# Scalar-engine work order between the first layer norm and the router, and early activation-table switches around the expert loop

A Trainium2 kernel in raw Bass, reviewed for correctness before it was run.

## The reference

~~~python
import math
import jax
import jax.numpy as jnp
from jax import lax
import numpy as np
D_MODEL = 1024
BATCH = 1
SEQ = 256
DEPTH = 2
D_MIX = D_MODEL
ML_HEADS = 4
ML_DH = 64
ML_W = ML_HEADS * ML_DH
ML_CHUNK = 64
SSM_HEADS = 4
SSM_P = 64
SSM_W = SSM_HEADS * SSM_P
SSM_GROUPS = 2
SSM_N = 64
SSM_CONV = 4
SSM_CONV_DIM = SSM_W + 2 * SSM_GROUPS * SSM_N
SSM_CHUNK = 64
AT_HEADS = 4
AT_DH = 64
AT_W = AT_HEADS * AT_DH
DILATED = ((128, 1), (512, 4), (2048, 16))
ROPE_THETA = 10000.0
GLA_HEADS = 4
GLA_DK = 32
GLA_DV = 64
GLA_W = GLA_HEADS * GLA_DV
GLA_GATE_RANK = 16
GLA_TAU = 16.0
GLA_CHUNK = 64
N_EXPERTS = 64
TOP_K = 8
N_GROUPS = 8
TOPK_GROUPS = 4
D_EXPERT = 256
D_SHARED = 256
ROUTED_SCALE = 2.5
MOE_BLOCK = 128
ALPHA = (2 * DEPTH) ** 0.25
BETA = (8 * DEPTH) ** -0.25
LN_EPS = 1e-5
IN_SIZES = (ML_W, ML_W, ML_W, ML_W, ML_HEADS, ML_HEADS,
            SSM_W, SSM_CONV_DIM, SSM_HEADS,
            AT_W, AT_W, AT_W,
            GLA_HEADS * GLA_DK, GLA_HEADS * GLA_DK, GLA_W, GLA_W, GLA_GATE_RANK)
D_IN = sum(IN_SIZES)
kernel_name = 'hybrid_mlstm_ssd_dilated_gla_moe'
def layer_norm(x, g, b):
    xf = x.astype(jnp.float32)
    mu = xf.mean(-1, keepdims=True)
    var = jnp.mean(jnp.square(xf - mu), -1, keepdims=True)
    y = (xf - mu) * lax.rsqrt(var + LN_EPS) * g.astype(jnp.float32) + b.astype(jnp.float32)
    return y.astype(x.dtype)
def head_norm(x, w, center):
    if center:
        x = x - x.mean(-1, keepdims=True)
    x = x * lax.rsqrt(jnp.mean(x * x, -1, keepdims=True) + LN_EPS)
    return x.reshape(*x.shape[:-2], -1) * w
def to_chunks(t, L):
    B, H, S = t.shape[:3]
    return jnp.moveaxis(t.reshape(B, H, S // L, L, *t.shape[3:]), 2, 0)
def from_chunks(t):
    nc, B, H, L = t.shape[:4]
    return jnp.moveaxis(t, 0, 2).reshape(B, H, nc * L, *t.shape[4:])
def mlstm_chunked(q, k, v, li, lf):
    B, H, S, dh = q.shape
    L = ML_CHUNK
    k = k * dh ** -0.5
    causal = jnp.tril(jnp.ones((L, L), bool))
    def step(carry, inp):
        C, n, m = carry
        qc, kc, vc, lic, lfc = inp
        b = jnp.cumsum(lfc, -1)
        log_d = jnp.where(causal, b[..., :, None] - b[..., None, :] + lic[..., None, :], -jnp.inf)
        log_inter = b + m[..., None]
        m_t = jnp.maximum(log_inter, log_d.max(-1))
        w_inter = jnp.exp(log_inter - m_t)
        s = jnp.einsum('bhtd,bhsd->bhts', qc, kc) * jnp.exp(log_d - m_t[..., None])
        num = jnp.einsum('bhts,bhsv->bhtv', s, vc) + w_inter[..., None] * jnp.einsum('bhtd,bhdv->bhtv', qc, C)
        den = s.sum(-1) + w_inter * jnp.einsum('bhtd,bhd->bht', qc, n)
        h = num / jnp.maximum(jnp.abs(den), jnp.exp(-m_t))[..., None]
        b_last = b[..., -1]
        log_s = b_last[..., None] - b + lic
        m_new = jnp.maximum(b_last + m, log_s.max(-1))
        w_s = jnp.exp(log_s - m_new[..., None])
        w_c = jnp.exp(b_last + m - m_new)
        kw = kc * w_s[..., None]
        C = w_c[..., None, None] * C + jnp.einsum('bhsd,bhsv->bhdv', kw, vc)
        n = w_c[..., None] * n + kw.sum(2)
        return (C, n, m_new), h
    init = (jnp.zeros((B, H, dh, dh), q.dtype), jnp.zeros((B, H, dh), q.dtype),
            jnp.full((B, H), -jnp.inf, q.dtype))
    _, h = lax.scan(step, init, tuple(to_chunks(t, L) for t in (q, k, v, li, lf)))
    return from_chunks(h)
def causal_conv(x, w, b):
    K, C = w.shape
    xp = jnp.pad(x, ((0, 0), (K - 1, 0), (0, 0)))
    y = lax.conv_general_dilated(xp, w[:, None, :], (1,), 'VALID',
                                 dimension_numbers=('NWC', 'WIO', 'NWC'), feature_group_count=C)
    return y + b
def ssd(x, dt, A, Bm, Cm, Dskip):
    Bsz, S, H, P = x.shape
    G, N = Bm.shape[2], Bm.shape[3]
    R = H // G
    L = SSM_CHUNK
    nc = S // L
    a = (dt * A).reshape(Bsz, nc, L, G, R)
    xc = (x * dt[..., None]).reshape(Bsz, nc, L, G, R, P)
    Bc = Bm.reshape(Bsz, nc, L, G, N)
    Cc = Cm.reshape(Bsz, nc, L, G, N)
    acs = jnp.cumsum(a, axis=2)
    causal = jnp.tril(jnp.ones((L, L), bool))
    seg = jnp.where(causal[:, :, None, None], acs[:, :, :, None] - acs[:, :, None, :], -jnp.inf)
    cb = jnp.einsum('bclgn,bcsgn->bclsg', Cc, Bc)
    y_diag = jnp.einsum('bclsgr,bcsgrp->bclgrp', cb[..., None] * jnp.exp(seg), xc)
    decay_states = jnp.exp(acs[:, :, -1:] - acs)
    states = jnp.einsum('bclgn,bclgrp->bcgrpn', Bc, decay_states[..., None] * xc)
    chunk_decay = jnp.exp(acs[:, :, -1])
    def step(s, inp):
        st, dec = inp
        return dec[..., None, None] * s + st, s
    s0 = jnp.zeros((Bsz, G, R, P, N), x.dtype)
    _, prev = lax.scan(step, s0, (jnp.moveaxis(states, 1, 0), jnp.moveaxis(chunk_decay, 1, 0)))
    prev = jnp.moveaxis(prev, 0, 1)
    y_off = jnp.einsum('bclgn,bcgrpn->bclgrp', Cc, prev) * jnp.exp(acs)[..., None]
    return (y_diag + y_off).reshape(Bsz, S, H, P) + x * Dskip[:, None]
def rope(x, pos):
    half = x.shape[-1] // 2
    inv = ROPE_THETA ** (-jnp.arange(half, dtype=jnp.float32) / half)
    ang = pos.astype(jnp.float32)[:, None] * inv
    cos = jnp.cos(ang)[None, :, None, :]
    sin = jnp.sin(ang)[None, :, None, :]
    x1, x2 = x[..., :half], x[..., half:]
    return jnp.concatenate([x1 * cos - x2 * sin, x2 * cos + x1 * sin], -1)
def dilated_branch(q, k, v, window, dilation):
    B, S, H, E = q.shape
    span = window // dilation
    nb = -(-S // window)
    pad = nb * window - S
    def blocks(t):
        t = jnp.pad(t, ((0, 0), (0, pad), (0, 0), (0, 0)))
        return t.reshape(B, nb, span, dilation, H, E)
    def with_prev(t):
        prev = jnp.pad(t, ((0, 0), (1, 0), (0, 0), (0, 0), (0, 0), (0, 0)))[:, :-1]
        return jnp.concatenate([prev, t], axis=2)
    qb = blocks(q)
    kk = with_prev(blocks(k))
    vv = with_prev(blocks(v))
    s = jnp.einsum('bnidhe,bnjdhe->bndhij', qb, kk) * E ** -0.5
    i = jnp.arange(span)[:, None]
    j = jnp.arange(2 * span)[None, :]
    rel = span + i - j
    valid = ((rel >= 0) & (rel <= span))[None] & ((jnp.arange(nb)[:, None, None] * span + j - span) >= 0)
    s = jnp.where(valid[None, :, None, None], s, -jnp.inf)
    m = s.max(-1, keepdims=True)
    p = jnp.exp(s - m)
    den = p.sum(-1)
    den_t = jnp.transpose(den, (0, 1, 4, 2, 3))
    o = jnp.einsum('bndhij,bnjdhe->bnidhe', p, vv) / den_t[..., None]
    lse = jnp.transpose(m[..., 0], (0, 1, 4, 2, 3)) + jnp.log(den_t)
    o = o.reshape(B, nb * window, H, E)[:, :S]
    lse = lse.reshape(B, nb * window, H)[:, :S]
    return o, lse
def gla_chunked(q, k, v, lg):
    B, H, S, dk = q.shape
    dv = v.shape[-1]
    L = GLA_CHUNK
    q = q * dk ** -0.5
    causal = jnp.tril(jnp.ones((L, L), bool))
    def step(state, inp):
        qc, kc, vc, gc = inp
        b = jnp.cumsum(gc, axis=2)
        diff = jnp.where(causal[:, :, None], b[:, :, :, None, :] - b[:, :, None, :, :], -jnp.inf)
        att = jnp.einsum('bhtsd,bhsd->bhts', qc[:, :, :, None, :] * jnp.exp(diff), kc)
        o = jnp.einsum('bhts,bhsv->bhtv', att, vc) + jnp.einsum('bhtd,bhdv->bhtv', qc * jnp.exp(b), state)
        b_last = b[:, :, -1:]
        state = jnp.exp(b_last[:, :, 0])[..., None] * state + jnp.einsum('bhsd,bhsv->bhdv', kc * jnp.exp(b_last - b), vc)
        return state, o
    s0 = jnp.zeros((B, H, dk, dv), q.dtype)
    _, o = lax.scan(step, s0, tuple(to_chunks(t, L) for t in (q, k, v, lg)))
    return from_chunks(o)
def token_mixer(x, w_in, ml_i_bias, ml_f_bias, ml_norm_w, ssm_conv_w, ssm_conv_b, ssm_dt_bias,
                ssm_a_log, ssm_d, ssm_norm_w, gla_gate_w2, gla_gate_b, gla_norm_w, w_out):
    B, S, _ = x.shape
    f32 = jnp.float32
    h = jnp.einsum('bsd,de->bse', x, w_in)
    parts = jnp.split(h, np.cumsum(IN_SIZES)[:-1].tolist(), axis=-1)
    (mq, mk, mv, mo, mi, mf, sz, sxbc, sdt, aq, ak, av, gq, gk, gv, gr, ga) = [p.astype(f32) for p in parts]
    def heads_first(t, n):
        return t.reshape(B, S, n, -1).transpose(0, 2, 1, 3)
    li = (mi + ml_i_bias.astype(f32)).transpose(0, 2, 1)
    lf = jax.nn.log_sigmoid(mf + ml_f_bias.astype(f32)).transpose(0, 2, 1)
    h_ml = mlstm_chunked(heads_first(mq, ML_HEADS), heads_first(mk, ML_HEADS), heads_first(mv, ML_HEADS), li, lf)
    y_ml = jax.nn.sigmoid(mo) * head_norm(h_ml.transpose(0, 2, 1, 3), ml_norm_w.astype(f32), True)
    xbc = jax.nn.silu(causal_conv(sxbc, ssm_conv_w.astype(f32), ssm_conv_b.astype(f32)))
    sx, sB, sC = jnp.split(xbc, [SSM_W, SSM_W + SSM_GROUPS * SSM_N], axis=-1)
    dt = jax.nn.softplus(sdt + ssm_dt_bias.astype(f32))
    A = -jnp.exp(ssm_a_log.astype(f32))
    y = ssd(sx.reshape(B, S, SSM_HEADS, SSM_P), dt, A, sB.reshape(B, S, SSM_GROUPS, SSM_N),
            sC.reshape(B, S, SSM_GROUPS, SSM_N), ssm_d.astype(f32))
    y = y.reshape(B, S, SSM_W) * jax.nn.silu(sz)
    y_ssm = y * lax.rsqrt(jnp.mean(y * y, -1, keepdims=True) + LN_EPS) * ssm_norm_w.astype(f32)
    pos = jnp.arange(S)
    q = rope(aq.reshape(B, S, AT_HEADS, AT_DH), pos)
    k = rope(ak.reshape(B, S, AT_HEADS, AT_DH), pos)
    v = av.reshape(B, S, AT_HEADS, AT_DH)
    outs, lses = zip(*[dilated_branch(q, k, v, w, d) for (w, d) in DILATED])
    wts = jax.nn.softmax(jnp.stack(lses), axis=0)
    y_at = jnp.einsum('gbsh,gbshe->bshe', wts, jnp.stack(outs)).reshape(B, S, AT_W)
    lg = jax.nn.log_sigmoid(ga @ gla_gate_w2.astype(f32) + gla_gate_b.astype(f32)) / GLA_TAU
    o = gla_chunked(heads_first(gq, GLA_HEADS), heads_first(gk, GLA_HEADS), heads_first(gv, GLA_HEADS),
                    heads_first(lg, GLA_HEADS))
    y_gla = head_norm(o.transpose(0, 2, 1, 3), gla_norm_w.astype(f32), False) * jax.nn.silu(gr)
    y = jnp.concatenate([y_ml, y_ssm, y_at, y_gla], axis=-1).astype(x.dtype)
    return jnp.einsum('bse,ed->bsd', y, w_out)
def moe(x, router_w, router_bias, w_gate, w_up, w_down, sh_gate, sh_up, sh_down):
    B, S, D = x.shape
    xf = x.reshape(-1, D)
    T = xf.shape[0]
    E = N_EXPERTS
    scores = jax.nn.sigmoid((xf @ router_w).astype(jnp.float32))
    sel = scores + router_bias.astype(jnp.float32)
    grp_score = lax.top_k(sel.reshape(T, N_GROUPS, E // N_GROUPS), 2)[0].sum(-1)
    _, top_g = lax.top_k(grp_score, TOPK_GROUPS)
    gmask = (top_g[..., None] == jnp.arange(N_GROUPS)).any(1)
    sel = jnp.where(jnp.repeat(gmask, E // N_GROUPS, axis=1), sel, -jnp.inf)
    _, top_e = lax.top_k(sel, TOP_K)
    g = jnp.take_along_axis(scores, top_e, axis=1)
    g = g / g.sum(-1, keepdims=True) * ROUTED_SCALE
    M = T * TOP_K
    e_flat = top_e.reshape(-1)
    tok_flat = jnp.repeat(jnp.arange(T, dtype=jnp.int32), TOP_K)
    order = jnp.argsort(e_flat)
    e_sorted = e_flat[order]
    tok_sorted = tok_flat[order]
    g_sorted = g.reshape(-1)[order]
    counts = jnp.zeros((E,), jnp.int32).at[e_flat].add(1)
    start = jnp.cumsum(counts) - counts
    padded = (counts + MOE_BLOCK - 1) // MOE_BLOCK * MOE_BLOCK
    pend = jnp.cumsum(padded)
    pstart = pend - padded
    dest = pstart[e_sorted] + jnp.arange(M, dtype=jnp.int32) - start[e_sorted]
    P = M + E * MOE_BLOCK
    nblk = P // MOE_BLOCK
    row_tok = jnp.full((P,), T, jnp.int32).at[dest].set(tok_sorted)
    row_gate = jnp.zeros((P,), g.dtype).at[dest].set(g_sorted)
    blk_exp = jnp.minimum(jnp.searchsorted(pend, jnp.arange(nblk, dtype=jnp.int32) * MOE_BLOCK, side='right'), E - 1)
    x_pad = jnp.concatenate([xf, jnp.zeros((1, D), xf.dtype)], axis=0)
    def body(acc, inp):
        tok, gate, e = inp
        xb = x_pad[tok]
        hb = jax.nn.silu(xb @ w_gate[e]) * (xb @ w_up[e])
        yb = (hb @ w_down[e]) * gate[:, None].astype(xb.dtype)
        return acc.at[tok].add(yb), None
    acc, _ = lax.scan(body, jnp.zeros((T + 1, D), x.dtype),
                      (row_tok.reshape(nblk, MOE_BLOCK), row_gate.reshape(nblk, MOE_BLOCK), blk_exp))
    shared = (jax.nn.silu(xf @ sh_gate) * (xf @ sh_up)) @ sh_down
    return (acc[:T] + shared).reshape(B, S, D)
def setup_inputs(seed: int = 0) -> dict:
    key = jax.random.key(seed)
    ks = iter(jax.random.split(key, 32))
    f32 = jnp.float32
    L = DEPTH
    D = D_MODEL
    def nrm(shape, scale):
        return jax.random.normal(next(ks), shape, f32) * scale
    x = nrm((BATCH, SEQ, D), 1.0)
    w_in = nrm((L, D, D_IN), D ** -0.5)
    ml_i_bias = nrm((L, ML_HEADS), 0.1)
    ml_f_bias = jnp.linspace(3.0, 6.0, ML_HEADS, dtype=f32)[None] + nrm((L, ML_HEADS), 0.1)
    ml_norm_w = 1.0 + nrm((L, ML_W), 0.02)
    ssm_conv_w = nrm((L, SSM_CONV, SSM_CONV_DIM), SSM_CONV ** -0.5)
    ssm_conv_b = nrm((L, SSM_CONV_DIM), 0.02)
    dt0 = jnp.exp(jax.random.uniform(next(ks), (L, SSM_HEADS), f32, math.log(1e-3), math.log(1e-1)))
    ssm_dt_bias = dt0 + jnp.log(-jnp.expm1(-dt0))
    ssm_a_log = jnp.log(jax.random.uniform(next(ks), (L, SSM_HEADS), f32, 1.0, 16.0))
    ssm_d = 1.0 + nrm((L, SSM_HEADS), 0.1)
    ssm_norm_w = 1.0 + nrm((L, SSM_W), 0.02)
    gla_gate_w2 = nrm((L, GLA_GATE_RANK, GLA_HEADS * GLA_DK), GLA_GATE_RANK ** -0.5)
    gla_gate_b = nrm((L, GLA_HEADS * GLA_DK), 0.1)
    gla_norm_w = 1.0 + nrm((L, GLA_W), 0.02)
    w_out = nrm((L, D_MIX, D), D_MIX ** -0.5 * BETA)
    ln1_g = 1.0 + nrm((L, D), 0.02)
    ln1_b = nrm((L, D), 0.02)
    router_w = nrm((L, D, N_EXPERTS), D ** -0.5)
    router_bias = nrm((L, N_EXPERTS), 0.01)
    exp_w_gate = nrm((L, N_EXPERTS, D, D_EXPERT), D ** -0.5)
    exp_w_up = nrm((L, N_EXPERTS, D, D_EXPERT), D ** -0.5)
    exp_w_down = nrm((L, N_EXPERTS, D_EXPERT, D), D_EXPERT ** -0.5 * BETA)
    sh_w_gate = nrm((L, D, D_SHARED), D ** -0.5)
    sh_w_up = nrm((L, D, D_SHARED), D ** -0.5)
    sh_w_down = nrm((L, D_SHARED, D), D_SHARED ** -0.5 * BETA)
    ln2_g = 1.0 + nrm((L, D), 0.02)
    ln2_b = nrm((L, D), 0.02)
    return {'x': x, 'w_in': w_in, 'ml_i_bias': ml_i_bias, 'ml_f_bias': ml_f_bias, 'ml_norm_w': ml_norm_w,
            'ssm_conv_w': ssm_conv_w, 'ssm_conv_b': ssm_conv_b, 'ssm_dt_bias': ssm_dt_bias,
            'ssm_a_log': ssm_a_log, 'ssm_d': ssm_d, 'ssm_norm_w': ssm_norm_w,
            'gla_gate_w2': gla_gate_w2, 'gla_gate_b': gla_gate_b, 'gla_norm_w': gla_norm_w,
            'w_out': w_out, 'ln1_g': ln1_g, 'ln1_b': ln1_b, 'router_w': router_w, 'router_bias': router_bias,
            'exp_w_gate': exp_w_gate, 'exp_w_up': exp_w_up, 'exp_w_down': exp_w_down,
            'sh_w_gate': sh_w_gate, 'sh_w_up': sh_w_up, 'sh_w_down': sh_w_down,
            'ln2_g': ln2_g, 'ln2_b': ln2_b}
def reference(x, w_in, ml_i_bias, ml_f_bias, ml_norm_w, ssm_conv_w, ssm_conv_b, ssm_dt_bias, ssm_a_log,
              ssm_d, ssm_norm_w, gla_gate_w2, gla_gate_b, gla_norm_w, w_out, ln1_g, ln1_b, router_w,
              router_bias, exp_w_gate, exp_w_up, exp_w_down, sh_w_gate, sh_w_up, sh_w_down, ln2_g, ln2_b):
    for l in range(DEPTH):
        y = token_mixer(x, w_in[l], ml_i_bias[l], ml_f_bias[l], ml_norm_w[l], ssm_conv_w[l], ssm_conv_b[l],
                        ssm_dt_bias[l], ssm_a_log[l], ssm_d[l], ssm_norm_w[l], gla_gate_w2[l], gla_gate_b[l],
                        gla_norm_w[l], w_out[l])
        x = layer_norm(ALPHA * x + y, ln1_g[l], ln1_b[l])
        y = moe(x, router_w[l], router_bias[l], exp_w_gate[l], exp_w_up[l], exp_w_down[l],
                sh_w_gate[l], sh_w_up[l], sh_w_down[l])
        x = layer_norm(ALPHA * x + y, ln2_g[l], ln2_b[l])
    return x
_drawn_inputs = setup_inputs
def setup_inputs(seed=0):
    import zlib
    import numpy as np
    out = dict(_drawn_inputs(seed))
    spreads = {}
    factors = {'ml_i_bias': 180.14, 'ml_norm_w': 4.495, 'ssm_norm_w': 2.984, 'gla_norm_w': 6.394}
    for name, (base, spread) in spreads.items():
        noise = np.random.default_rng([zlib.crc32(name.encode()), seed]).standard_normal(out[name].shape)
        drawn = base * np.exp(spread * noise) if base else spread * noise
        out[name] = jnp.asarray(drawn.astype(out[name].dtype))
    for name, factor in factors.items():
        out[name] = (out[name] * factor).astype(out[name].dtype)
    return out
~~~

## The kernel before

This version passed the check below.

Parts that the change does not touch are left out, as marked.

~~~python
from contextlib import ExitStack
import concourse.bass as bass
from concourse import mybir
F32 = mybir.dt.float32
I32 = mybir.dt.int32
BF16 = mybir.dt.bfloat16
ALU = mybir.AluOpType
ACT = mybir.ActivationFunctionType
AX = mybir.AxisListType.X
P = 128
T = 256
NT = T // P
D = 1024
KD = D // P
DEPTH = 2
H = 4
DH = 64
DK = 32
EXPERTS = 64
PAIRS = EXPERTS // 2
TOP_K = 8
GROUPS = 8
F = 256
CAP = 64
ROUNDS = T // CAP
ALPHA = (2 * DEPTH) ** 0.25
EPS = 1e-5
TAU = 16.0
BLK = 32
NB = T // BLK
SCORE = 3 * P
CLAMP = 80.0
GROUPS_IN = [
# ... lines 34 to 36 left out
UNITS = [max(g[1] // 256, 1) for g in GROUPS_IN]
FIRST = {g[0]: sum(UNITS[:i]) for i, g in enumerate(GROUPS_IN)}
YORDER = (0, 3, 2, 1)
ROW = {}
# ... lines 41 to 45 left out
ROWS = _at
COL = {"bias": slice(0, 1), "a_log": slice(1, 2), "gla_b": slice(2, 3), "taps": slice(3, 19),
       "conv_b": slice(19, 23), "gate_w2": slice(23, 151)}
COLS = 151
CST = {}
# ... lines 51 to 56 left out
CSTS = _at
def hybrid_kernel(nc, x_in, w_in, cols_in, rows_in, cst_in, w_out, router_w, e_gate, e_up, e_down,
                  sh_gate, sh_up, sh_down, out, debug=None, layers=DEPTH):
    with ExitStack() as ctx:
        def sb(name, n, dt=F32):
            return ctx.enter_context(nc.sbuf_tensor(name, [P, n], dt))
        def sem(name):
            return ctx.enter_context(nc.semaphore(name))
        wbuf = sb("wbuf", 24576)
        stage = sb("stage", 8192)
        X = sb("X", NT * D)
        XT = sb("XT", KD * T)
        ACC = sb("ACC", NT * D)
# ... lines 70 to 84 left out
        Xv = view(X, 0, NT, D)
        XT3 = view(XT, 0, KD, T)
        ACCv = view(ACC, 0, NT, D)
        wgu = [view(wbuf, 8192 * b, 2, 2, KD, F) for b in range(2)]
# ... lines 89 to 122 left out
        PT = scr(H, SCORE)
# ... lines 124 to 126 left out
            n = 1
            for d in dims:
                n *= d
            at = mpos[0]
            mpos[0] += n
            assert mpos[0] <= 5632, mpos
            return view(misc, at, *dims)
        z = mscr(T)
        lt = mscr(T)
        lsg = mscr(T)
        lsp = mscr(T)
        R = mscr(T)
        C0 = mscr(T)
        MR = mscr(T)
        RC = mscr(NT, P)
        nac = mscr(NT, H)
        enm = mscr(NT, H)
        acol = mscr(1)
        rm = mscr(2, 2)
        rden = mscr(NT, H)
        aden = mscr(NT, H)
        st1 = mscr(NT, H)
        st2 = mscr(NT, H)
        st3 = mscr(NT, H)
        E = [mscr(SCORE) for _ in range(2)]
        Pm = [mscr(SCORE) for _ in range(2)]
        pml = mscr(H, SCORE)
        tmp = view(misc, 0, NT, 256)
        mpos[0] = 0
        def mscr16(*dims):
            n = 1
            for d in dims:
                n *= d
            ap = mscr(n // 2).bitcast(BF16)
            names = "abcd"[:len(dims)]
            return ap if len(dims) == 1 else ap.rearrange(
                "p (" + " ".join(names) + ") -> p " + " ".join(names), **{c: d for c, d in zip(names, dims)})
        Sel = [mscr16(NT, 2, CAP) for _ in range(2)]
        SelT = [mscr16(T) for _ in range(2)]
        Gp = [mscr16(NT, 2, 4) for _ in range(2)]
        gslot = mscr(4)[:, 0:1]
        XG = mscr(KD, 2 * CAP)
        HS = mscr(F)
        Hh = mscr(F)
        HT = mscr(2, 2 * CAP)
        Y3 = mscr16(3, D)
        YR = mscr(D)
        G = mscr(NT, EXPERTS)
        rank = mscr(NT, EXPERTS)
        SC = mscr(NT, EXPERTS)
        Gs = mscr16(NT, EXPERTS, 4)
        ident16 = mscr16(P)
        X3 = [stage[:, 2048 + D * i:2048 + D * (i + 1)].bitcast(BF16).rearrange("p (t d) -> p t d", t=NT)
              for i in range(3)]
        r0 = 512
        selm = view(misc, r0, NT, EXPERTS)
        selr = view(misc, r0 + 128, NT, EXPERTS)
        m8 = view(misc, r0 + 256, NT, GROUPS, 8)
        grp = view(misc, r0 + 384, NT, GROUPS)
        cmp1 = view(misc, r0 + 400, NT, GROUPS, GROUPS)
        cmp2 = view(misc, r0 + 528, NT, GROUPS, GROUPS)
        gmask = view(misc, r0 + 656, NT, GROUPS)
        t8 = view(misc, r0 + 672, NT, 8)
        Mk = view(misc, r0 + 688, NT, EXPERTS)
        gs = view(misc, r0 + 816, NT)
        cnt = view(misc, r0 + 818, 2)
        shh = view(misc, 3872, NT, F)
        lnb = sb("lnb", 64)
        bst = view(lnb, 0, NT, 2, 6)
        bag = view(lnb, 24, NT, 2)
        rstd = view(lnb, 28, NT)
        def C(name):
            return cst[:, CST[name]]
        ident = C("ident")
        before = C("before")
        ones = C("ones")
        sh_w = view(wbuf, 16384, 2, KD, F)
        sh_d = view(stage, 0, 2, D)
        rw = view(stage, 6144, KD, EXPERTS)
        wo = view(stage, 0, KD, D)
        shT = view(stage, 6656, 2, T)
        ps = [ctx.enter_context(nc.psum_tensor(f"ps{i}", [P, 512], F32)) for i in range(4)]
        psA = ctx.enter_context(nc.psum_tensor("psA", [P, 4, 512], F32))
        ps = [t[:, :] for t in ps] + [psA[:, i, :] for i in range(4)]
        cst_loaded = sem("cst_loaded")
        in_loaded = [sem(f"in_loaded{b}") for b in range(2)]
        gu_loaded = [sem(f"gu_loaded{b}") for b in range(2)]
        dn_loaded = [sem(f"dn_loaded{b}") for b in range(2)]
        gu_used = [sem(f"gu_used{b}") for b in range(2)]
        dn_used = [sem(f"dn_used{b}") for b in range(2)]
        layer_done = sem("layer_done")
        layer_open = sem("layer_open")
        out_stored = sem("out_stored")
        sp_held = sem("sp_held")
        pool_held = sem("pool_held")
        cleared = []
        def lsem(name):
            s = sem(name)
            cleared.append(s)
            return s
        cols_loaded = lsem("cols_loaded")
        rows_loaded = lsem("rows_loaded")
        wo_loaded = [lsem(f"wo_loaded{b}") for b in range(2)]
        router_loaded = lsem("router_loaded")
        shared_loaded = lsem("shared_loaded")
        shared_down_loaded = lsem("shared_down_loaded")
        mixers_done = lsem("mixers_done")
        proj_done = lsem("proj_done")
        proj_read = lsem("proj_read")
        xt_done = lsem("xt_done")
        xt_read = lsem("xt_read")
        gate_rows = lsem("gate_rows")
        gla_gate = lsem("gla_gate")
        logs_ready = lsem("logs_ready")
        gla_logs = lsem("gla_logs")
        rows_ready = lsem("rows_ready")
        cols_done = lsem("cols_done")
        cols_ready = lsem("cols_ready")
        conv_raw = lsem("conv_raw")
        conv_ready = lsem("conv_ready")
        sxt_done = lsem("sxt_done")
        sx_ready = lsem("sx_ready")
        rope_ready = lsem("rope_ready")
        qkt_done = lsem("qkt_done")
        qkt_read = lsem("qkt_read")
        score_done = lsem("score_done")
        score_read = lsem("score_read")
        bc_done = lsem("bc_done")
        bc_read = lsem("bc_read")
        arg_ready = lsem("arg_ready")
        exp_ready = lsem("exp_ready")
        prob_ready = lsem("prob_ready")
        prob_used = lsem("prob_used")
        at_arg = lsem("at_arg")
        at_exp = lsem("at_exp")
        at_prob = lsem("at_prob")
        at_tr = lsem("at_tr")
        at_trc = lsem("at_trc")
        at_used = lsem("at_used")
        o_done = lsem("o_done")
        o_read = lsem("o_read")
        gla_arg = lsem("gla_arg")
        gla_exp = lsem("gla_exp")
# ... lines 270 to 319 left out
        SHARED_BANK = (4, 5, 6, 3)
# ... lines 321 to 403 left out
        def _(pe):
# ... lines 405 to 410 left out
            def transpose_x(u, n0=0):
                xs = Xv.rearrange("p t (q k) -> p t k q", k=KD)
                if u >= 2:
                    pe.wait_ge(xt_read, n0 + u - 1)
                for kk in range(4):
                    mm = pe.transpose(ps[u % 2][:, kk * P:(kk + 1) * P], xs[:, u // 2, 4 * (u % 2) + kk, :], ident)
                mm.then_inc(xt_done, 1)
            def transposed_scores(bank, keys, queries):
                pe.matmul(bank[:, 0:T], keys[:, 0:P], queries[:, 0:T], start=True, stop=True)
# ... lines 420 to 526 left out
            BETWEEN = {
# ... lines 528 to 539 left out
            with pe.Fori(0, layers) as l:
                base = pe.snap(before_dp)
                for u in range(4):
                    transpose_x(u)
                pe.wait_ge(xt_read, 4)
                u = 0
                count = [0, 0]
                for gi, (name, n, chan) in enumerate(GROUPS_IN):
# ... lines 548 to 551 left out
                    for h in range(UNITS[gi]):
# ... lines 553 to 555 left out
                        if chan:
                            for m in range(min(2, n // P)):
                                for k in range(KD):
                                    c = (2 * h + m) * P
                                    mm = pe.matmul(bank[:, m * T:(m + 1) * T], w[:, k, c:c + P], XT3[:, k, :],
                                                   start=(k == 0), stop=(k == KD - 1))
                        else:
                            for k in range(KD):
                                mm = pe.matmul(bank, XT3[:, k, h * P:(h + 1) * P], w[:, k, :],
                                               start=(k == 0), stop=(k == KD - 1))
                        mm.then_inc(proj_done, 1)
# ... lines 567 to 576 left out
                for i, m in enumerate(YORDER):
# ... lines 578 to 587 left out
                    for t in range(NT):
                        for n in range(2):
                            for k in range(2 * m, 2 * m + 2):
                                mm = pe.matmul(ps[4 + 2 * t + n], XT3[:, k, t * P:(t + 1) * P],
                                               wo[:, k, n * 512:(n + 1) * 512], start=(i == 0 and k == 2 * m),
                                               stop=(i == 3 and k == 2 * m + 1))
                            if i == 3:
                                mm.then_inc(op_done, 1)
                def shared_gate_up(t):
                    for k in range(KD):
                        mm = pe.matmul(ps[4 + t], XT3[:, k, t * P:(t + 1) * P], sh_w[:, :, k, :],
                                       start=(k == 0), stop=(k == KD - 1))
                    mm.then_inc(sh_done, 1)
# ... lines 601 to 608 left out
                transpose_x(1, 4)
                pe.wait_ge(xt_read, 6)
                pe.wait_ge(shared_loaded, 32)
                shared_gate_up(0)
                pe.wait_ge(x1_ready, 2)
                transpose_x(2, 4)
                transpose_x(3, 4)
                pe.wait_ge(xt_read, 8)
                pe.wait_ge(router_loaded, 16)
                for t in range(NT):
                    for k in range(KD):
                        mm = pe.matmul(ps[2][:, t * EXPERTS:(t + 1) * EXPERTS], XT3[:, k, t * P:(t + 1) * P],
                                       rw[:, k, :], start=(k == 0), stop=(k == KD - 1))
                mm.then_inc(rt_done, 1)
# ... lines 623 to 711 left out
        def _(act):
# ... lines 713 to 722 left out
            with act.Fori(0, layers) as l:
                own[0] = 0
                base = act.snap(before_dp)
                def xt_half(n0):
                    for t in range(NT):
                        act.wait_ge(xt_done, n0 + 2 * t + 1)
                        if n0 + t:
                            act.wait_ge(xt_read, n0 + 2 * t)
                        copy(XT3[:, 0:4, t * P:(t + 1) * P],
                             ps[0].rearrange("p (k t) -> p k t", k=4)).then_inc(xt_read, 1)
                xt_half(0)
                act.wait_ge(cols_loaded, 16)
# ... lines 735 to 786 left out
                act.activation(ge[:, 0, :], gd1, ACT.Exp)
                act.activation(ge[:, 1, :], gd1, ACT.Exp, scale=-1.0)
                act.activation(ge[:, 2, :], gd2, ACT.Exp)
                for j in range(1, NB):
                    k0 = BLK * (j * (j - 1) // 2)
                    ins = act.activation(kx[:, k0:k0 + BLK * j], gb[:, 0:BLK * j], ACT.Exp, scale=-1.0,
                                         bias=gb[:, BLK * j - 1:BLK * j])
                ins.then_inc(gla_exp, 1)
                act.wait_ge(cols_ready, 2)
                ml_exp(0)
                ml_exp(1)
                unit(FIRST["conv"], (convin[:, 0:2, 3:T + 3], both))
                ml_exp(2)
                ml_exp(3)
                unit(FIRST["conv"] + 1, (convin[:, 2:4, 3:T + 3], both))
                act.wait_ge(qkt_done, 1)
                for c in range(2):
                    ins = copy(aqkT[:, 2 * c:2 * c + 2, :], ps[6 + c].rearrange("p (m t) -> p m t", m=2))
                ins.then_inc(qkt_read, 1)
                halves = slice(0, 256), slice(256, 512)
                unit(8, (gv[:, 0, :], halves[0]), (gr[:, 0, :], halves[1]))
                at_exp_of(0)
                at_exp_of(1)
                unit(9, (gv[:, 1, :], halves[0]), (gr[:, 1, :], halves[1]))
                act.wait_ge(conv_raw, 1)
                for c in range(4):
                    ins = act.activation(convout[:, c, :], convout[:, c, :], ACT.Silu, bias=colp[:, 19 + c:20 + c])
                ins.then_inc(conv_ready, 1)
                at_copy(0)
                at_copy(1)
                at_exp_of(2)
                at_exp_of(3)
                act.wait_ge(dve_own, 1)
                unit(10, (mvx[:, 0, :, 0:DH], halves[0]), (mo[:, 0, :], halves[1]))
                at_copy(2)
                at_copy(3)
                unit(11, (mvx[:, 1, :, 0:DH], halves[0]), (mo[:, 1, :], halves[1]))
                unit(12, (av[:, 0, :], halves[0]), (sz[:, 0, :], halves[1]))
                ssm_exp(0)
                ssm_exp(1)
                unit(13, (av[:, 1, :], halves[0]), (sz[:, 1, :], halves[1]))
                ssm_exp(2)
                ssm_exp(3)
                link(act.activation(mo, mo, ACT.Sigmoid))
                link(act.activation(gr, gr, ACT.Silu))
                link(act.activation(sz, sz, ACT.Silu))
                act.sem_inc(gates_ready, 1)
                for i, (m, root) in enumerate(zip(YORDER, (st1, st2, None, st3))):
                    if root is not None:
                        n = (1, 2, None, 3)[i]
                        act.wait_ge(rms_in, n)
                        act.activation(root, root, ACT.Sqrt).then_inc(rms_out, 1)
                    act.wait_ge(yt_done, i + 1)
                    copy(XT3[:, 2 * m:2 * m + 2, :],
                         ps[(3, 0, 1, 2)[i]].rearrange("p (k t) -> p k t", k=2)).then_inc(yt_read, 1)
                def root(t):
                    act.wait_ge(rms_in, 4 + t)
                    act.activation(rstd[:, t:t + 1], rstd[:, t:t + 1], ACT.Sqrt).then_inc(rms_out, 1)
                def xt_unit(u):
                    act.wait_ge(xt_done, 4 + u + 1)
                    copy(XT3[:, 4 * (u % 2):4 * (u % 2) + 4, (u // 2) * P:(u // 2 + 1) * P],
                         ps[u % 2].rearrange("p (k t) -> p k t", k=4)).then_inc(xt_read, 1)
                def gate_of(t):
                    act.wait_ge(sh_done, t + 1)
                    act.activation(shh[:, t, :], ps[4 + t][:, 0:F], ACT.Sigmoid).then_inc(sh_silu, 1)
                root(0)
                xt_unit(0)
                xt_unit(1)
                act.wait_ge(op_done, 4)
                copy(X3[0][:, 0, :], Xv[:, 0, :]).then_inc(x_hi, 1)
                root(1)
                xt_unit(2)
                act.wait_ge(x1_ready, 2)
                copy(X3[0][:, 1, :], Xv[:, 1, :]).then_inc(x_hi, 1)
                gate_of(0)
                for t in range(NT):
                    act.wait_ge(x_rest, t + 1)
                    copy(X3[1][:, t, :], ACCv[:, t, :]).then_inc(x_mid, 1)
                act.wait_ge(rt_done, 1)
                act.activation(SC, ps[2][:, 0:NT * EXPERTS].rearrange("p (t e) -> p t e", t=NT),
                               ACT.Sigmoid).then_inc(score_sig, 1)
                gate_of(1)
                act.wait_ge(sht_done, 1)
                copy(shT, ps[7].rearrange("p (k t) -> p k t", k=2)).then_inc(sht_read, 1)
                act.wait_ge(rounds_ready, 1)
                last = act.value_load(last_pair2[0:1, 0:1], min_val=PAIRS // 2 - 1, max_val=ROUNDS * PAIRS // 2 - 1)
                pairs2 = last + 1
                def gathered_half(g):
                    act.wait_ge(gathered, 2 * g + 1)
                    copy(XG[:, 0:4, :], ps[1].rearrange("p (k s) -> p k s", k=4)).then_inc(xg_act, 1)
                act.sem_inc(ht_done, 1)
                gathered_half(0)
                with act.Fori(0, pairs2) as j:
                    for b in range(2):
                        g = 2 * j + b
                        act.wait_ge(gu_used[b], base + j + 2)
                        act.wait_ge(h_done, g + 1)
                        act.activation(HS, ps[0][:, 0:F], ACT.Silu).then_inc(silu_done, 1)
                        gathered_half(g + 1)
                        act.wait_ge(ht_tr, g + 2)
                        copy(HT, ps[7][:, 0:T].rearrange("p (k s) -> p k s", k=2)).then_inc(ht_done, 1)
                        act.wait_ge(sc_done, 4 * g + 4)
                        for n, s in enumerate((slice(0, 512), slice(512, D))):
                            if n == 0:
                                act.wait_ge(dn_half, g + 1)
                            else:
                                act.wait_ge(dn_used[b], base + j + 2)
                            copy(Y3[:, 0, s], ps[3 + n]).then_inc(ys_hi, 1)
                        for n, s in enumerate((slice(0, 512), slice(512, D))):
                            act.wait_ge(ys_rest, 2 * g + n + 1)
                            copy(Y3[:, 1, s], YR[:, s]).then_inc(ys_mid, 1)
                for t in range(NT):
                    act.wait_ge(rms_in, 6 + t)
                    act.activation(rstd[:, t:t + 1], rstd[:, t:t + 1], ACT.Sqrt).then_inc(rms_out, 1)
                act.reg_add(before_dp, before_dp, pairs2)
                act.sem_inc(layer_done, 1)
                act.wait_ge(layer_open, l + 1)
        @block.vector
        def _(dve):
            own = [0]
            def link(ins):
                own[0] += 1
                ins.then_inc(dve_own, 1)
                dve.wait_ge(dve_own, own[0])
            def tt(o, a, b, op):
                return dve.tensor_tensor(o, a, b, op)
            def mul(o, a, b):
                return tt(o, a, b, ALU.mult)
            def add(o, a, b):
                return tt(o, a, b, ALU.add)
            def heads(ap):
                return ap.rearrange("p t (h d) -> p t h d", h=H)
            def over(ap, n):
                return ap.unsqueeze(3).broadcast_to([P, ap.shape[1], ap.shape[2], n])
            def layer_norm(t, src, g, b, n):
                for h in range(2):
                    link(dve.bn_stats(bst[:, t, h, :], src[:, t, h * 512:(h + 1) * 512]))
                link(dve.bn_aggr(bag[:, t, :], bst[:, t, :, :].rearrange("p n s -> p (n s)")))
                link(dve.tensor_scalar(rstd[:, t:t + 1], bag[:, t, 1:2], EPS, None, ALU.add))
                dve.sem_inc(rms_in, 1)
                link(dve.scalar_tensor_tensor(src[:, t, :], src[:, t, :], bag[:, t, 0:1], rowp[:, ROW[g]],
                                              ALU.subtract, ALU.mult))
                dve.wait_ge(rms_out, n)
                link(dve.reciprocal(rstd[:, t:t + 1], rstd[:, t:t + 1]))
                link(dve.scalar_tensor_tensor(Xv[:, t, :], src[:, t, :], rstd[:, t:t + 1], rowp[:, ROW[b]],
                                              ALU.mult, ALU.add))
            before_dp = dve.alloc_register("dve_before")
            dve.reg_mov(before_dp, 0)
            dve.wait_ge(cst_loaded, 32)
            with dve.Fori(0, layers) as l:
                own[0] = 0
                base = dve.snap(before_dp)
                link(dve.memset(mvx[:, :, :, DH:DH + 1], 1.0))
                link(dve.memset(convin[:, :, 0:3], 0.0))
                link(dve.memset(R, 0.0))
                link(dve.memset(PT, 0.0))
                def xt_half(n0):
                    for t in range(NT):
                        dve.wait_ge(xt_done, n0 + 2 * t + 2)
                        dve.wait_ge(xt_read, n0 + 2 * t + 1)
                        dve.tensor_copy(XT3[:, 4:8, t * P:(t + 1) * P],
                                        ps[1].rearrange("p (k t) -> p k t", k=4)).then_inc(xt_read, 1)
                xt_half(0)
                dve.wait_ge(logs_ready, 1)
                fr, dr = slice(32, 32 + H), slice(64, 64 + H)
                link(dve.scalar_tensor_tensor(lsg[fr], z[fr], 0.0, lt[fr], ALU.min, ALU.subtract))
                link(dve.scalar_tensor_tensor(lsp[dr], z[dr], 0.0, lt[dr], ALU.max, ALU.add))
                link(dve.tensor_copy(R[96:96 + H], lsp[dr]))
                link(dve.tensor_scalar(lsp[dr], lsp[dr], acol[dr], -1.0, ALU.mult, ALU.mult))
                link(dve.tensor_tensor_scan(R[dr], ones[dr], lsp[dr], 0.0, ALU.mult, ALU.add))
                link(dve.tensor_tensor_scan(lsg[fr], ones[fr], lsg[fr], 0.0, ALU.mult, ALU.add))
                link(dve.tensor_copy(C0[0:H], lsg[fr]))
                link(tt(R[0:H], z[0:H], C0[0:H], ALU.subtract))
                link(dve.tensor_tensor_scan(MR[0:H], R[0:H], R[0:H], -3.0e38, ALU.max, ALU.max))
                link(add(C0[0:H], C0[0:H], MR[0:H]))
                link(dve.tensor_copy(R[fr], C0[0:H]))
                dve.sem_inc(rows_ready, 1)
                dve.wait_ge(gla_logs, 1)
                link(dve.scalar_tensor_tensor(gl, gdec, 0.0, gl, ALU.min, ALU.subtract))
                link(dve.tensor_scalar(gl, gl, 1.0 / TAU, None, ALU.mult))
                link(dve.tensor_tensor_scan(gb, ones, gl, 0.0, ALU.mult, ALU.add))
                b3 = gb.rearrange("p (j i) -> p j i", i=BLK)
                link(tt(gd1.rearrange("p (j i) -> p j i", i=BLK), b3,
# ... lines 970 to 1097 left out
                        cst[r, CST["tri"]].unsqueeze(1).broadcast_to([BLK, H, BLK]))
                    if jj > 0:
                        dve.tensor_copy(PT[0:BLK * jj, :, col:col + BLK], psA[0:BLK * jj, :, col:col + BLK])
                link(dve.tensor_copy(PT[:, :, P:2 * P], psA[:, :, P:2 * P]))
                dve.sem_inc(gla_pt, 1)
                ssm_arg(0)
                ssm_arg(1)
                dve.wait_ge(o_done, 1)
                for t in range(NT):
                    o = ps[2 + t][:, 0:H * (DH + 1)].rearrange("p (h d) -> p h d", h=H)
                    den = rden[:, t, :].unsqueeze(2)
                    link(dve.tensor_scalar(den, o[:, :, DH:DH + 1], -1.0, None, ALU.mult))
                    link(tt(den, den, o[:, :, DH:DH + 1], ALU.max))
                    link(tt(rden[:, t, :], rden[:, t, :], enm[:, t, :], ALU.max))
                    link(dve.reciprocal(rden[:, t, :], rden[:, t, :]))
                    link(mul(ACCv[:, t, 0:256].rearrange("p (h d) -> p h d", h=H), o[:, :, 0:DH],
                             den.broadcast_to([P, H, DH])))
                dve.sem_inc(o_read, 1)
                ssm_prob(0)
                ssm_prob(1)
                link(dve.tensor_reduce(st2.unsqueeze(3), heads(yml), AX, ALU.add))
                link(dve.tensor_scalar(st2, st2, 1.0 / DH, None, ALU.mult))
                link(tt(heads(yml), heads(yml), over(st2, DH), ALU.subtract))
                mean_square(st1, yml, tmp, 1.0 / DH)
                ssm_arg(2)
                ssm_arg(3)
                ssm_prob(2)
                ssm_prob(3)
                dve.sem_inc(rms_in, 1)
                dve.wait_ge(gates_ready, 1)
                link(mul(yml, yml, row("ml_norm")))
                link(mul(yml, yml, mo))
                dve.wait_ge(rms_out, 1)
                link(dve.reciprocal(st1, st1))
                link(mul(heads(yml), heads(yml), over(st1, DH)))
                dve.sem_inc(y_ready, 1)
                dve.wait_ge(o_done, 2)
                link(dve.tensor_copy(ygl, ps[0].rearrange("p (t c) -> p t c", t=NT)))
                mean_square(st2, ygl, tmp, 1.0 / DH)
                dve.sem_inc(rms_in, 1)
                link(mul(ygl, ygl, row("gla_norm")))
                link(mul(ygl, ygl, gr))
                dve.wait_ge(rms_out, 2)
                link(dve.reciprocal(st2, st2))
                link(mul(heads(ygl), heads(ygl), over(st2, DH)))
                dve.sem_inc(y_ready, 1)
                dve.wait_ge(o_done, 3)
                link(dve.reciprocal(aden, aden))
                link(mul(heads(yat), ps[1].rearrange("p (t h d) -> p t h d", t=NT, h=H), over(aden, DH)))
                dve.sem_inc(y_ready, 1)
                dve.wait_ge(o_done, 4)
                link(add(ysm, sx, ps[2].rearrange("p (t c) -> p t c", t=NT)))
                link(mul(ysm, ysm, sz))
                link(mul(tmp, ysm, ysm))
                link(dve.memset(st3, 1.0))
                link(dve.tensor_reduce(st3[:, :, 0:1], tmp, AX, ALU.add))
                link(dve.tensor_scalar(st3, st3, 1.0 / 256, EPS, ALU.mult, ALU.add))
                dve.sem_inc(rms_in, 1)
                dve.sem_inc(mixers_done, 1)
                link(mul(ysm, ysm, row("ssm_norm")))
                dve.wait_ge(rms_out, 3)
                link(dve.reciprocal(st3, st3))
                link(mul(ysm, ysm, st3[:, :, 0:1].broadcast_to([P, NT, 256])))
                dve.sem_inc(y_ready, 1)
                for t in range(NT):
                    for n in range(2):
                        dve.wait_ge(op_done, 2 * t + n + 1)
                        xs = Xv[:, t, n * 512:(n + 1) * 512]
                        link(dve.scalar_tensor_tensor(xs, xs, ALPHA, ps[4 + 2 * t + n], ALU.mult, ALU.add))
                    layer_norm(t, Xv, "ln1_g", "ln1_b", 4 + t)
                    dve.sem_inc(x1_ready, 1)
                dve.wait_ge(xt_done, 8)
                dve.wait_ge(xt_read, 7)
                dve.tensor_copy(XT3[:, 4:8, P:T], ps[1].rearrange("p (k t) -> p k t", k=4)).then_inc(xt_read, 1)
                for t in range(NT):
                    dve.wait_ge(x_hi, t + 1)
                    tt(ACCv[:, t, :], Xv[:, t, :], X3[0][:, t, :], ALU.subtract).then_inc(x_rest, 1)
                link(dve.memset(SelT[1], 0.0))
                link(dve.memset(Y3, 0.0))
                dve.sem_inc(ys_lo, 2)
                link(dve.tensor_copy(ident16, ident))
                for t in range(NT):
                    dve.wait_ge(x_mid, t + 1)
                    tt(X3[2][:, t, :], ACCv[:, t, :], X3[1][:, t, :], ALU.subtract).then_inc(x_split, 1)
                def shared_hidden(t):
                    dve.wait_ge(sh_silu, t + 1)
                    link(mul(shh[:, t, :], shh[:, t, :], ps[4 + t][:, 0:F]))
                    mul(shh[:, t, :], shh[:, t, :], ps[4 + t][:, F:2 * F]).then_inc(sh_hid, 1)
                shared_hidden(0)
                dve.wait_ge(score_sig, 1)
                rb = rowp[:, ROW["router_bias"]].unsqueeze(1).broadcast_to([P, NT, EXPERTS])
                link(add(selm, SC, rb))
                for t in range(NT):
                    for g in range(GROUPS):
                        ins = dve.max(m8[:, t, g, :], selm[:, t, 8 * g:8 * g + 8])
                link(ins)
                link(add(grp.unsqueeze(3), m8[:, :, :, 0:1], m8[:, :, :, 1:2]))
                theirs = grp.unsqueeze(2).broadcast_to([P, NT, GROUPS, GROUPS])
                mine = grp.unsqueeze(3).broadcast_to([P, NT, GROUPS, GROUPS])
                link(tt(cmp1, theirs, mine, ALU.is_gt))
                link(tt(cmp2, theirs, mine, ALU.is_equal))
                earlier = C("earlier").rearrange("p (a b) -> p a b", a=GROUPS).unsqueeze(1)\
                    .broadcast_to([P, NT, GROUPS, GROUPS])
                link(mul(cmp2, cmp2, earlier))
                link(add(cmp1, cmp1, cmp2))
                link(dve.tensor_reduce(gmask.unsqueeze(3), cmp1, AX, ALU.add))
                link(dve.tensor_scalar(gmask, gmask, float(GROUPS // 2), None, ALU.is_lt))
                gm = over(gmask, 8)
                s4 = selm.rearrange("p t (g e) -> p t g e", g=GROUPS)
                link(mul(s4, s4, gm))
                link(dve.tensor_scalar(gmask, gmask, -1.0, 1.0e30, ALU.add, ALU.mult))
                link(add(s4, s4, gm))
                for t in range(NT):
                    link(dve.max(t8[:, t, :], selm[:, t, :]))
                    link(dve.match_replace(selr[:, t, :], t8[:, t, :], selm[:, t, :], -3.0e38))
                link(dve.tensor_scalar(Mk, selr, -2.0e38, None, ALU.is_lt))
                dve.sem_inc(mask_ready, 1)
                shared_hidden(1)
                link(mul(G, SC, Mk))
                link(dve.tensor_reduce(gs.unsqueeze(2), G, AX, ALU.add))
                link(dve.reciprocal(gs, gs))
                link(dve.tensor_scalar(gs, gs, 2.5, None, ALU.mult))
                link(mul(G, G, gs.unsqueeze(2).broadcast_to([P, NT, EXPERTS])))
                dve.wait_ge(rank_done, 1)
                rk = ps[3][:, 0:NT * EXPERTS].rearrange("p (t e) -> p t e", t=NT)
                link(dve.scalar_tensor_tensor(rank, rk, 1.0, Mk, ALU.add, ALU.mult))
                link(dve.tensor_scalar(rank, rank, -1.0, None, ALU.add))
                link(dve.tensor_reduce(cnt[:, 0:1], ps[3][:, 2 * EXPERTS:3 * EXPERTS], AX, ALU.max))
                link(dve.memset(cnt[:, 1:2], 1.0))
                for r in range(1, ROUNDS):
                    link(dve.scalar_tensor_tensor(cnt[:, 1:2], cnt[:, 0:1], float(CAP * r), cnt[:, 1:2],
                                                  ALU.is_gt, ALU.add))
                link(dve.tensor_scalar(last_pair2[:, :], cnt[:, 1:2], float(PAIRS // 2), -1.0, ALU.mult, ALU.add))
                dve.sem_inc(rounds_ready, 1)
                link(dve.memset(Gs, 0.0))
                link(dve.tensor_copy(Gs[:, :, :, 0:1], G.unsqueeze(3)))
                link(tt(G.unsqueeze(3), G.unsqueeze(3), Gs[:, :, :, 0:1], ALU.subtract))
                link(dve.tensor_copy(Gs[:, :, :, 1:2], G.unsqueeze(3)))
                link(tt(Gs[:, :, :, 2:3], G.unsqueeze(3), Gs[:, :, :, 1:2], ALU.subtract))
                dve.sem_inc(h_done, 1)
                dve.sem_inc(st_done, 1)
                slot = C("slot").unsqueeze(1).unsqueeze(1).broadcast_to([P, NT, 2, CAP])
                def selection(g, b):
                    e0 = (g % PAIRS) * 2
                    mine = rank[:, :, bass.ds(e0, 2)]
                    tt(Sel[b], slot, over(mine, CAP), ALU.is_equal).then_inc(sel_ready, 1)
                    dve.tensor_copy(Gp[b], Gs[:, :, bass.ds(e0, 2), :]).then_inc(selg_ready, 1)
                    dve.wait_ge(sel_ready, g + 1)
                    dve.tensor_scalar(mine, mine, -float(CAP), None, ALU.add).then_inc(rank_next, 1)
                    dve.wait_ge(rank_next, g + 1)
                def map_columns(g, b):
                    dve.wait_ge(st_tr, g + 1)
                    dve.tensor_copy(SelT[b], selT_ps)
                    for e in range(2):
                        r = slice(CAP * e, CAP * (e + 1))
                        ins = dve.tensor_reduce(gslot[r, :], gate_ps[r, 4 * e:4 * e + 4], AX, ALU.add)
# ... lines 1254 to 1306 left out
IN_AT = {"mlstm_qk": (0,), "conv": (1288,), "gla_qk": (2572,), "mlstm_vo": (512,), "gla_vr": (2828,),
# ... lines 1308 to 1367 left out
def build(nc, arrays, **more):
    import numpy as np
    a = {}
    for name, v in arrays.items():
        a[name] = nc.dram_tensor(f"in_{name}", v.shape, mybir.dt.from_np(v.dtype), kind="ExternalInput").ap()
    out = nc.dram_tensor("out_0", (T, D), F32, kind="ExternalOutput").ap()
# ... lines 1374 to 1388 left out
~~~

## The change

The change shortens the scalar engine's critical path in the MoE half of each layer. The three-way bf16 split of X now runs before the last transposed-X copies and the shared-expert gate, and the vector engine's order is rearranged to match. Two one-column activations into a new scratch column `spare` bring in the Silu table before the expert loop and the Sqrt table after it. The table switches then overlap with waiting instead of sitting in front of the first real Silu and the last real Sqrt.

~~~diff
--- before.py
+++ after.py
@@ -194,8 +194,9 @@
         lnb = sb("lnb", 64)
         bst = view(lnb, 0, NT, 2, 6)
         bag = view(lnb, 24, NT, 2)
         rstd = view(lnb, 28, NT)
+        spare = view(lnb, 30, 1)
         def C(name):
             return cst[:, CST[name]]
         ident = C("ident")
         before = C("before")
@@ -854,15 +855,15 @@
                 xt_unit(1)
                 act.wait_ge(op_done, 4)
                 copy(X3[0][:, 0, :], Xv[:, 0, :]).then_inc(x_hi, 1)
                 root(1)
-                xt_unit(2)
                 act.wait_ge(x1_ready, 2)
                 copy(X3[0][:, 1, :], Xv[:, 1, :]).then_inc(x_hi, 1)
-                gate_of(0)
                 for t in range(NT):
                     act.wait_ge(x_rest, t + 1)
                     copy(X3[1][:, t, :], ACCv[:, t, :]).then_inc(x_mid, 1)
+                xt_unit(2)
+                gate_of(0)
                 act.wait_ge(rt_done, 1)
                 act.activation(SC, ps[2][:, 0:NT * EXPERTS].rearrange("p (t e) -> p t e", t=NT),
                                ACT.Sigmoid).then_inc(score_sig, 1)
                 gate_of(1)
@@ -873,8 +874,9 @@
                 pairs2 = last + 1
                 def gathered_half(g):
                     act.wait_ge(gathered, 2 * g + 1)
                     copy(XG[:, 0:4, :], ps[1].rearrange("p (k s) -> p k s", k=4)).then_inc(xg_act, 1)
+                act.activation(spare, rstd[:, 0:1], ACT.Silu)
                 act.sem_inc(ht_done, 1)
                 gathered_half(0)
                 with act.Fori(0, pairs2) as j:
                     for b in range(2):
@@ -894,8 +896,9 @@
                             copy(Y3[:, 0, s], ps[3 + n]).then_inc(ys_hi, 1)
                         for n, s in enumerate((slice(0, 512), slice(512, D))):
                             act.wait_ge(ys_rest, 2 * g + n + 1)
                             copy(Y3[:, 1, s], YR[:, s]).then_inc(ys_mid, 1)
+                act.activation(spare, rstd[:, 0:1], ACT.Sqrt)
                 for t in range(NT):
                     act.wait_ge(rms_in, 6 + t)
                     act.activation(rstd[:, t:t + 1], rstd[:, t:t + 1], ACT.Sqrt).then_inc(rms_out, 1)
                 act.reg_add(before_dp, before_dp, pairs2)
@@ -1165,21 +1168,23 @@
                         xs = Xv[:, t, n * 512:(n + 1) * 512]
                         link(dve.scalar_tensor_tensor(xs, xs, ALPHA, ps[4 + 2 * t + n], ALU.mult, ALU.add))
                     layer_norm(t, Xv, "ln1_g", "ln1_b", 4 + t)
                     dve.sem_inc(x1_ready, 1)
-                dve.wait_ge(xt_done, 8)
-                dve.wait_ge(xt_read, 7)
-                dve.tensor_copy(XT3[:, 4:8, P:T], ps[1].rearrange("p (k t) -> p k t", k=4)).then_inc(xt_read, 1)
                 for t in range(NT):
                     dve.wait_ge(x_hi, t + 1)
                     tt(ACCv[:, t, :], Xv[:, t, :], X3[0][:, t, :], ALU.subtract).then_inc(x_rest, 1)
                 link(dve.memset(SelT[1], 0.0))
                 link(dve.memset(Y3, 0.0))
                 dve.sem_inc(ys_lo, 2)
                 link(dve.tensor_copy(ident16, ident))
-                for t in range(NT):
+                def third_part(t):
                     dve.wait_ge(x_mid, t + 1)
                     tt(X3[2][:, t, :], ACCv[:, t, :], X3[1][:, t, :], ALU.subtract).then_inc(x_split, 1)
+                third_part(0)
+                dve.wait_ge(xt_done, 8)
+                dve.wait_ge(xt_read, 7)
+                dve.tensor_copy(XT3[:, 4:8, P:T], ps[1].rearrange("p (k t) -> p k t", k=4)).then_inc(xt_read, 1)
+                third_part(1)
                 def shared_hidden(t):
                     dve.wait_ge(sh_silu, t + 1)
                     link(mul(shh[:, t, :], shh[:, t, :], ps[4 + t][:, 0:F]))
                     mul(shh[:, t, :], shh[:, t, :], ps[4 + t][:, F:2 * F]).then_inc(sh_hid, 1)
~~~

## The check

The check is the build for the chip, then a run in the instruction-level simulator with its race detector on. The run must end, and the outputs must be finite and agree with the reference within bounds. The ways it can end:

A. it passes
B. a data race: two accesses to the same memory (SBUF, PSUM or DRAM) that nothing orders, a PSUM bank conflict among them
C. a semaphore race: a wait that different increments can meet, or an increment or clear that is not ordered with a wait and can change what the wait sees
D. deadlock or hang: instructions wait on each other for ever, whether the build finds the cycle, the simulator stops, or the run times out
E. NaN or inf turns up in an output or on the way
F. wrong values: finite, but they differ from the reference by more than the check allows
G. a read of memory that was never written or still holds another tile's data, or an access out of bounds
H. the build refuses the kernel: no space, an operand or instruction that the hardware rules do not allow, or a check of the builder such as low-precision accumulation
I. the chip stops the program with an error

## The review, before the run

**Layout.** `bst` takes `lnb` columns 0–23, `bag` 24–27 and `rstd` 28–29. `spare` takes column 30 of 64. It overlaps none of these, and nothing reads it.

**Reordered split, deadlock.**
- ACT runs `root(1)`, which lets DVE finish `layer_norm(1)` and raise `x1_ready` to 2. ACT then copies `X3[0][:, 1, :]`, so `x_hi` is 2.
- DVE no longer waits for `xt_done` 8 before its subtractions. It gives `x_rest` 1 and 2, and ACT answers with `x_mid` 1 and 2.
- needs `xt_read` 6 and `x1_ready` 2 for `transpose_x(2, 4)` and `transpose_x(3, 4)`. `xt_unit(0)` and `xt_unit(1)` give the 6.
- `xt_unit(2)` then takes `xt_read` to 7. DVE waits for 7, copies and makes it 8, and the router matmuls follow. No cycle was found.

**Reordered split, data.**
- `X3` lies over `wo` in `stage`. ACT still waits for `op_done` 4 before its first `X3` write, and DVE has also passed all four.
- `ACCv` is overwritten after the out-projection, so the transposes of y have finished.
- The memsets of `SelT[1]` and `Y3` now come earlier, but still after `op_done` 4 and `x_hi` 2. The mixers' scratch readers are done by then.
- `third_part(t)` waits for `x_mid`, which follows `x_rest`, so its `ACCv` read is ordered.
- `ps[0]` and `ps[1]` are not rewritten until `xt_read` 8.

**Semaphore counts.** `xt_read` goes 5, 6, 7 from ACT and 8 from DVE, which first waits for 7. The totals of `x_mid`, `x_split` and `sh_silu` are unchanged.

**Silu warm-up.** It reads `rstd[:, 0:1]` after `rounds_ready`. DVE's linked `reciprocal` on that column is long finished. The next DVE write to it is in the second layer norm, after later ACT increments that DVE depends on. This read is safe. The two writes of `spare` are on one engine, with many ordered handshakes between them.

**Sqrt warm-up, the place that deserves the least trust.** After the loop ACT issues `act.activation(spare, rstd[:, 0:1], ACT.Sqrt)`. Only after that does it execute `act.wait_ge(rms_in, 6 + t)`.
- The second layer norm presumably reuses the same `layer_norm` helper. For t = 0 that helper writes `rstd[:, 0:1]` with `link(dve.tensor_scalar(rstd[:, t:t + 1], bag[:, t, 1:2], EPS, ...))`.
- That write comes before `dve.sem_inc(rms_in, 1)` and before DVE's wait on `rms_out`.
- ACT's last increment before the warm-up is the final `ys_mid`, on the preceding copy. That increment covers the copy, not the later read.
- The warm-up has no `then_inc`. ACT's next increment is `rms_out`, and DVE waits for that only after its write.
- In the other direction, ACT reads before its `rms_in` wait. Neither order is enforced, so ACT's read and DVE's write of one column are unordered in every layer.

In time the read probably comes first, since DVE still has the last scatter, accumulation and statistics to go through. The Trainium skill's "Architecture — The Big Picture" says engines synchronise only through semaphores, so that margin is not an order. The result in `spare` is discarded, so values stay right, but a detector working on ordering should report the pair. Reading a column that DVE never rewrites there, such as a constant, would avoid it.

**Numerics.** Both warm-up inputs are positive and finite, and all real arithmetic is unchanged.

**Remaining doubt.** Part of the DVE tail is not shown. A wait there on some later ACT increment would close the race, but ACT issues none between the warm-up and `rms_out`. A detector that looks only at overlap in time could miss it.

Chances: A 22%, B 70%, C 2%, D 2%, E 0.5%, F 1.5%, G 1%, H 1%, I 0%.

Forecast: B

## The result

The version failed with a data race.

~~~text
RaceCondition: Single-core race (core 0)
WRITE(lnb) without proper synchronization with prior op READ(lnb) which is Activation instruction #325, but this WRITE is only synchronized with Activation instructions through #324.
Prior Instruction I-1604 : ACT Activation out=[dt.float32@lnb_set+30:[[64, 128], [1, 1]]] in=[dt.float32@lnb_set+28:[[64, 128], [1, 1]], 0, 1, 0] func=ActivationFunctionType.Sqrt 
Current Instruction I-2434 : DVE TensorScalarPtr wait:S[dve_own]>=197 out=[dt.float32@lnb_set+28:[[64, 128], [1, 1]]] in=[dt.float32@lnb_set+25:[[64, 128], [1, 1]], 0.00001] op0=AluOpType.add reverse0=False op1=AluOpType.bypass reverse1=False apply_transpose=False is_tensor_scalar_addr=False is_scalar_tensor_tensor=False is_tensor_tensor_scan=False negate_second_output=False  update:S[dve_own]++1
~~~

## The repair

A later version passed the same check. Against the failing version:

~~~diff
--- before.py
+++ after.py
@@ -869,19 +869,19 @@
                 gate_of(1)
                 act.wait_ge(sht_done, 1)
                 copy(shT, ps[7].rearrange("p (k t) -> p k t", k=2)).then_inc(sht_read, 1)
                 act.wait_ge(rounds_ready, 1)
                 last = act.value_load(last_pair2[0:1, 0:1], min_val=PAIRS // 2 - 1, max_val=ROUNDS * PAIRS // 2 - 1)
                 pairs2 = last + 1
                 def gathered_half(g):
                     act.wait_ge(gathered, 2 * g + 1)
                     copy(XG[:, 0:4, :], ps[1].rearrange("p (k s) -> p k s", k=4)).then_inc(xg_act, 1)
-                act.activation(spare, rstd[:, 0:1], ACT.Silu)
+                act.activation(spare, ones[:, 0:1], ACT.Silu)
                 act.sem_inc(ht_done, 1)
                 gathered_half(0)
                 with act.Fori(0, pairs2) as j:
                     for b in range(2):
                         g = 2 * j + b
                         act.wait_ge(gu_used[b], base + j + 2)
                         act.wait_ge(h_done, g + 1)
                         act.activation(HS, ps[0][:, 0:F], ACT.Silu).then_inc(silu_done, 1)
                         gathered_half(g + 1)
@@ -891,19 +891,19 @@
                         for n, s in enumerate((slice(0, 512), slice(512, D))):
                             if n == 0:
                                 act.wait_ge(dn_half, g + 1)
                             else:
                                 act.wait_ge(dn_used[b], base + j + 2)
                             copy(Y3[:, 0, s], ps[3 + n]).then_inc(ys_hi, 1)
                         for n, s in enumerate((slice(0, 512), slice(512, D))):
                             act.wait_ge(ys_rest, 2 * g + n + 1)
                             copy(Y3[:, 1, s], YR[:, s]).then_inc(ys_mid, 1)
-                act.activation(spare, rstd[:, 0:1], ACT.Sqrt)
+                act.activation(spare, ones[:, 0:1], ACT.Sqrt)
                 for t in range(NT):
                     act.wait_ge(rms_in, 6 + t)
                     act.activation(rstd[:, t:t + 1], rstd[:, t:t + 1], ACT.Sqrt).then_inc(rms_out, 1)
                 act.reg_add(before_dp, before_dp, pairs2)
                 act.sem_inc(layer_done, 1)
                 act.wait_ge(layer_open, l + 1)
         @block.vector
         def _(dve):
             own = [0]
~~~

## Which parts matter

Each of these was run through the same check:

- only the part of the repair at lines 878 to 878 (from `act.activation(spare, rstd[:, 0:1], ACT.Silu)`) of the failing version: failed with a data race, as before
- only the part of the repair at lines 900 to 900 (from `act.activation(spare, rstd[:, 0:1], ACT.Sqrt)`) of the failing version: passed the check

## Why

**The fault.** The cause is one added line after the expert loop: `act.activation(spare, rstd[:, 0:1], ACT.Sqrt)`. It reads `rstd[:, 0:1]` on the scalar engine, before `act.wait_ge(rms_in, 6 + t)`, and it carries no `then_inc`.

The other party is the second layer norm on the vector engine; its call is among the lines left out. For t = 0 the helper `layer_norm` runs `link(dve.tensor_scalar(rstd[:, t:t + 1], bag[:, t, 1:2], EPS, None, ALU.add))`. That writes the same column, and only afterwards does `dve.sem_inc(rms_in, 1)` run.

The addresses in the message agree.
- `rstd` is `view(lnb, 28, NT)`, so `rstd[:, 0:1]` is column 28. The vector write goes to `lnb_set+28`.
- `bag` starts at column 24 with two entries per t, so `bag[:, 0, 1:2]` is column 25. That is the input of the write, together with 0.00001, which is `EPS`.
- `spare` is column 30, the output of the Sqrt activation.

**Why nothing orders the pair.** In scalar-engine code order come the loop's last `copy(Y3[:, 1, s], YR[:, s]).then_inc(ys_mid, 1)`, then the warm-up, then the `rms_in` wait, then the real Sqrt with `.then_inc(rms_out, 1)`.
- The vector engine reaches its write having waited for increments up to the last `ys_mid`. It waits for `rms_out` only later in the helper.
- The scalar engine's wait on `rms_in` comes after the warm-up, so it does not put the read behind the write.

The message states this gap of one: the prior read is "#325", and the write "is only synchronized with Activation instructions through #324". That #324 is the last `ys_mid` copy follows from code order. The lines that wait on `ys_mid` are left out, so this step is an inference.

**The repair.** Both warm-ups now read `ones[:, 0:1]`, and the runs of single parts separate them.
- With only the Sqrt line (900) changed, the check passes. The Silu warm-up still reads `rstd` in that run.
- With only the Silu line (878) changed, the data race stays.

So line 900 is the whole cure. It is a real cure and not a way round the check. `ones` is `C("ones")`, a slice of the constant tensor that the shown code only reads, so the shown code has no vector write left to conflict with the read. The value was always thrown away, and only the function's name is needed for the table load.

Line 878 has nothing to do with this failure. The Silu warm-up read `rstd` after `rounds_ready`, behind the first layer norm's writes. Many scalar increments follow it, `silu_done` and `ys_mid` among them. The lines in which the vector engine would wait on them are left out, but the message has the failing write synchronised with the scalar engine through #324, and the Silu warm-up comes earlier than that in code order. Reading a constant there is tidier but was not needed.

The reordering of `xt_unit(2)`, `gate_of(0)` and `third_part` is present in both passing runs, so it is not at fault.

**Not settled.** The message does not say which layer the pair belongs to. By the code the same pair occurs in every layer. Giving the warm-up its own increment for the vector engine to wait on before its write, or placing it after the first `rms_in` wait, should also order the pair (both not run). The second would move the table switch back behind the wait it was meant to hide under. The runs do not show whether the early table switches save any time.

## On a chip

Probably no harm to the results: the scalar engine may read the old or the new value of column 28, but the result goes to `spare`, which nothing in the shown code reads, and a read does not disturb the vector engine's write. This rests on the code; nothing shown ran on a chip.

## The review in hindsight

The review chose B and named the failing pair: the Sqrt warm-up's read of `rstd[:, 0:1]` against the `tensor_scalar` write in `layer_norm`. The step that decided it was asking which scalar increment covers the read: "That increment covers the copy, not the later read." The tool's "#325" and "#324" are that same gap. It also looked in the other direction, noting that "ACT reads before its `rms_in` wait", so the order was closed on neither side.

It kept the two warm-ups apart and called the Silu read safe. The part runs agree, since changing only the Sqrt line passes. Its suggested remedy, a constant that the vector engine never rewrites, is what the repair does.

The remaining doubt named two ways to a pass: a wait in the part of the vector engine's tail that is not shown, and a detector that looks only at overlap in time. The message speaks of missing synchronisation, so a likely early read gave no protection here.

## What to carry to other kernels

A dummy instruction added only for a side effect, such as loading an activation table, still reads and writes memory, and its operands need ordering like any others. When one is placed ahead of a wait, look for the next write of its input on another engine, and for an increment, attached to the dummy or to a later compute instruction that the same engine executes, that this writer waits on before it writes. A neighbouring increment on an earlier instruction does not cover it. A simple choice of input is a constant that nothing rewrites and whose load the engine has already waited for, with an output column that nothing else uses.
